# A change to a kernel

A Trainium2 kernel in Tile. Each change is traced through the code before it is run; then its result is given, and at the end why.

## The inputs

From the reference program:

~~~python
D_MODEL = 1024
BATCH = 1
SEQ = 1024
DEPTH = 1
CHUNK = 64
Q_BLOCK = 128
PLE_DIM = 256
FOX_HEADS = 8
FOX_HEAD_DIM = 64
FOX_WIDTH = FOX_HEADS * FOX_HEAD_DIM
RWKV_HEADS = 8
RWKV_HEAD_DIM = 64
RWKV_WIDTH = RWKV_HEADS * RWKV_HEAD_DIM
DECAY_LORA = 64
AAA_LORA = 64
GATE_LORA = 128
VRES_LORA = 32
D_FF = 2816
CONV_WIDTH = 3
N_BRANCH = 2
FOX_COLS = 3 * FOX_WIDTH + FOX_HEADS
RWKV_COLS = 3 * RWKV_WIDTH + DECAY_LORA + AAA_LORA + GATE_LORA
GATE_COLS = N_BRANCH * D_MODEL
N_IN = FOX_COLS + RWKV_COLS + GATE_COLS
RMS_EPS = 1e-6
GN_EPS = 64e-5
NEG_BIG = -1e30
kernel_name = "hybrid_fox_rwkv7_convffn_ple"
_first_inputs = setup_inputs
~~~

The reference program's inputs, by name, type and shape:

~~~text
x: float32 [1, 1024, 1024]
p: float32 [1, 1, 1024, 256]
g_mix: float32 [1, 1024]
w_in: float32 [1, 1024, 5384]
b_f: float32 [1, 8]
g_qnorm: float32 [1, 64]
g_knorm: float32 [1, 64]
mu_shift: float32 [1, 1792]
w_decay_up: float32 [1, 64, 512]
w0: float32 [1, 512]
w_aaa_up: float32 [1, 64, 512]
a0: float32 [1, 512]
w_gate_up: float32 [1, 128, 512]
k_k: float32 [1, 512]
k_a: float32 [1, 512]
r_k: float32 [1, 8, 64]
gn_g: float32 [1, 512]
gn_b: float32 [1, 512]
w_vres_down: float32 [0, 1024, 32]
w_vres_up: float32 [0, 32, 512]
v0: float32 [0, 512]
w_o_fox: float32 [1, 512, 1024]
w_o_rwkv: float32 [1, 512, 1024]
w_out: float32 [1, 1024, 1024]
g_ffn: float32 [1, 1024]
w_up: float32 [1, 1024, 5632]
conv_w: float32 [1, 3, 5632]
conv_b: float32 [1, 5632]
w_down: float32 [1, 2816, 1024]
g_ple: float32 [1, 1024]
w_ple_gate: float32 [1, 1024, 1024]
w_ple_up: float32 [1, 256, 1024]
~~~

## The kernel

This version passes the check below. Parts that the changes do not touch are left out, as marked.

~~~python
import numpy as np
import concourse.bass as bass
import concourse.tile as tile
from concourse import mybir
F32 = mybir.dt.float32
F32R = mybir.dt.float32r
BF16 = mybir.dt.bfloat16
AF = mybir.ActivationFunctionType
ALU = mybir.AluOpType
AX = mybir.AxisListType
PSUM = bass.MemoryType.PSUM
P = 128
T = 1024
D = 1024
NTB = T // P
NKB = D // P
C = 64
NC = T // C
HP = 4
DFF = 2816
NFB = DFF // P
RMS_EPS = 1e-6
GN_EPS = 64e-5
NEG = -1e30
EM05 = float(np.float32(np.exp(-0.5)))
O_Q, O_K, O_V, O_F = 0, 512, 1024, 1536
O_R = 1544
O_G = 1544 + 1792
(PC_MU, PC_A0, PC_KK, PC_KA, PC_RK, PC_GNG, PC_GNB, PC_QN, PC_KN) = (0, 14, 18, 22, 26, 30, 34, 38, 39)
PC_CW = 40
NPAR = 40 + 176
(X_V, X_GE, X_RE, X_GO, X_RO, X_R, X_BE, X_BO) = range(8)
NX = 8
def flat(gens):
    for g in gens:
        yield from g
def run(gen):
    for _ in gen:
        pass
def interleave(*parts):
    live = [[g, n, 0.0] for g, n in parts]
    while live:
        it = min(live, key=lambda e: e[2] / e[1])
        try:
            it[2] += next(it[0]) or 0.0
        except StopIteration:
            live.remove(it)
def merge(*gens):
    live = list(gens)
    while live:
        for g in list(live):
            try:
                yield next(g)
            except StopIteration:
                live.remove(g)
class Net:
    def __init__(self, tc, a, out, dbg=None):
        self.tc, self.nc, self.a, self.out = tc, tc.nc, a, out
        self.dbg = dbg or {}
        self.live = []
        self.wq = tc.nc.sync
    def dump(self, name, sb, idx=None):
        if name in self.dbg:
            d = self.dbg[name]
            self.nc.sync.dma_start(d if idx is None else d[idx], sb)
    def pool(self, name, bufs=1, space=None, side=None):
# ... lines 67 to 71 left out
        cm = self.tc.tile_pool(**kw)
        p = cm.__enter__()
        self.live.append(cm)
        def close():
            self.live.remove(cm)
            cm.__exit__(None, None, None)
        return p, close
    def consts(self, tmp):
        nc, a = self.nc, self.a
        cp = self.cp
        self.ident = cp.tile([P, P], F32, name="ident")
# ... lines 83 to 85 left out
        self.triu = cp.tile([P, P], F32, name="triu")
# ... lines 87 to 89 left out
        self.ones = cp.tile([P, P], F32, name="ones")
        nc.gpsimd.memset(self.ones, 1.0)
        self.bones = cp.tile([P, P], F32, name="bones")
# ... lines 93 to 95 left out
        self.ind2 = cp.tile([P, 2], F32, name="ind2")
        nc.vector.tensor_copy(self.ind2, self.bones[:, 0:128:64])
        self.tri = cp.tile([P, P], F32, name="tri")
        nc.vector.tensor_mul(self.tri, self.triu, self.bones)
        nc.vector.tensor_scalar(self.tri, self.tri, -EM05, None, op0=ALU.mult)
        self.smask = cp.tile([P, P], F32, name="smask")
# ... lines 102 to 109 left out
        cm = tmp.tile([P, P], F32, name="cm")
# ... lines 111 to 113 left out
        self.cmask = cp.tile([P, P], BF16, name="cmask")
        nc.vector.tensor_copy(self.cmask, cm)
        self.identb = cp.tile([P, P], BF16, name="identb")
        nc.vector.tensor_copy(self.identb, self.ident)
        self.par = cp.tile([P, NPAR], F32, name="par")
        self.omu = cp.tile([P, 14], F32, name="omu")
        self.oka = cp.tile([P, 4], F32, name="oka")
        self.qn8 = cp.tile([P, 1], F32, name="qn8")
        self.junk1 = cp.tile([P, 1], F32, name="junk1")
        nc.scalar.activation(self.junk1, self.ones[:, 0:1], AF.Sqrt)
        self.pend = cp.tile([P, HP, NC], F32, name="pend")
    def params(self, part, pool, psum):
        nc, a = self.nc, self.a
        at, n = ((0, 40), (40, 88), (128, 88))[part]
        rows = pool.tile([n, P], F32, name=f"rows{part}", tag=f"rows{part}", bufs=1)
# ... lines 129 to 136 left out
        elif part == 1:
            dma(rows, a["conv_w"][0:2, :].rearrange("j (n p) -> (j n) p", p=P))
        else:
            dma(rows[0:44, :], a["conv_w"][2:3, :].rearrange("j (n p) -> (j n) p", p=P))
            dma(rows[44:88, :], a["conv_b"].rearrange("(n p) -> n p", p=P))
        pt = psum.tile([P, 512], F32, name="ps", tag="ps")
        nc.tensor.transpose(pt[:, 0:n], rows, self.ident[0:n, 0:n])
        nc.vector.tensor_copy(self.par[:, at:at + n], pt[:, 0:n])
        if part == 0:
            nc.vector.tensor_scalar(self.omu, self.par[:, PC_MU:PC_MU + 14], -1.0, 1.0, op0=ALU.mult, op1=ALU.add)
            nc.vector.tensor_scalar(self.oka, self.par[:, PC_KA:PC_KA + 4], -1.0, 1.0, op0=ALU.mult, op1=ALU.add)
            nc.vector.tensor_scalar(self.qn8, self.par[:, PC_QN:PC_QN + 1], 0.125, None, op0=ALU.mult)
    def pc(self, at, j=0):
        return self.par[:, at + j:at + j + 1]
    def split(self, raw, H, L, eng=None):
        eng = eng or self.nc.vector
        n = raw.shape[1]
        parts = [(H, L, raw)]
        if len(raw.shape) == 3 and n * raw.shape[2] > 1024:
            parts = [(H[:, i:i + n // 2], L[:, i:i + n // 2], raw[:, i:i + n // 2]) for i in (0, n // 2)]
        for h, l, r in parts:
            self.nc.scalar.copy(h, r)
            eng.tensor_sub(l, r, h.bitcast(F32))
    def wload(self, src, pool=None, tag="w", bufs=None, eng=None, rbufs=None):
        nc, pool = self.nc, pool or self.wp
        k, n = src.shape[0] // P, src.shape[1]
        kw = {} if bufs is None else dict(bufs=bufs)
        raw = pool.tile([P, k, n], F32, name=tag + "r", tag=tag + "r", **(dict(bufs=rbufs) if rbufs else kw))
        self.wq.dma_start(raw, src.rearrange("(k p) n -> p k n", p=P))
        H = pool.tile([P, k, n], F32R, name=tag + "h", tag=tag + "h", **kw)
        L = pool.tile([P, k, n], F32R, name=tag + "l", tag=tag + "l", **kw)
        self.split(raw, H[:], L[:], eng)
        return H, L
    def mm3(self, ps, pairs):
        nc = self.nc
        n = len(pairs)
        for i, ((lh, ll), (rh, rl)) in enumerate(pairs):
            nc.tensor.matmul(ps, lhsT=lh, rhs=rh, start=(i == 0), stop=False)
            nc.tensor.matmul(ps, lhsT=lh, rhs=rl, start=False, stop=False)
            nc.tensor.matmul(ps, lhsT=ll, rhs=rh, start=False, stop=(i == n - 1))
    def gemmT(self, o, W, h):
        nc = self.nc
        (H, L), (hh, hl) = W, h
        for k in range(NKB):
            nc.tensor.matmul(o, lhsT=H[:, k, :], rhs=hh[:, k, :], start=(k == 0), stop=False)
            nc.tensor.matmul(o, lhsT=H[:, k, :], rhs=hl[:, k, :], start=False, stop=False)
            nc.tensor.matmul(o, lhsT=L[:, k, :], rhs=hh[:, k, :], start=False, stop=(k == NKB - 1))
            yield 0.65
    def rsqrt(self, y, m, tmp):
        nc = self.nc
        nc.scalar.activation(tmp, m, AF.Sqrt)
        nc.vector.reciprocal(y, tmp)
        nc.vector.tensor_mul(tmp, y, y)
        nc.vector.tensor_mul(tmp, tmp, m)
        nc.vector.tensor_scalar(tmp, tmp, -0.5, 1.5, op0=ALU.mult, op1=ALU.add)
        nc.vector.tensor_mul(y, y, tmp)
    def gain(self, name, g=None):
        if g is None:
            g = self.wp.tile([P, D], F32, name="wr", tag="wr")
        self.nc.sync.dma_start(g, self.a[name].rearrange("(o n) -> o n", o=1).broadcast_to([P, D]))
        return g
    def rms_scale(self, src, xn, stp):
        nc = self.nc
        st = stp.tile([P, 4], F32, name="nst", tag="nst", bufs=4)
        nc.scalar.activation(xn, src, AF.Square, accum_out=st[:, 0:1])
        nc.vector.tensor_scalar(st[:, 1:2], st[:, 0:1], 1.0 / D, RMS_EPS, op0=ALU.mult, op1=ALU.add)
        self.rsqrt(st[:, 2:3], st[:, 1:2], st[:, 3:4])
        return st[:, 2:3]
    def rmsT(self, tb, src, g, hT, xn, scale, pool=False):
        nc = self.nc
        if pool:
            nc.gpsimd.tensor_mul(xn, src, g)
            nc.vector.tensor_scalar(xn, xn, scale, None, op0=ALU.mult)
        else:
            nc.vector.scalar_tensor_tensor(xn, src, scale, g, op0=ALU.mult, op1=ALU.mult)
        self.turn(tb, xn, hT)
    def turn(self, tb, xn, hT):
        nc = self.nc
        hh, hl = hT[tb // 4]
        ts = slice((tb % 4) * P, (tb % 4) * P + P)
        for k4 in range(0, NKB, 4):
            ps = self.ps.tile([P, 512], F32, name="ps", tag="ps")
            for k in range(4):
                nc.tensor.transpose(ps[:, k * P:k * P + P], xn[:, (k4 + k) * P:(k4 + k) * P + P], self.ident)
            p3 = ps[:].rearrange("p (k t) -> p k t", t=P)
            nc.scalar.copy(hh[:, k4:k4 + 4, ts], p3)
            nc.vector.tensor_sub(hl[:, k4:k4 + 4, ts], p3, hh[:, k4:k4 + 4, ts].bitcast(F32))
    def norm_rows(self, tb, g, xn, stp):
        x = self.x1[tb]
        self.nc.vector.scalar_tensor_tensor(xn, x, self.rms_scale(x, xn, stp), g, op0=ALU.mult, op1=ALU.mult)
        return xn
    def norm(self, tb, g, hT, xn, stp):
        self.turn(tb, self.norm_rows(tb, g, xn, stp), hT)
    def htile(self, pool, name):
        return tuple(pool.tile([P, NKB, 512], F32R, name=name + x, tag=name + x, bufs=1) for x in "hl")
    def shift(self, ps, mi, zs):
        nc = self.nc
        nc.scalar.activation(zs, ps, AF.Copy, scale=self.omu[:, mi:mi + 1])
        nc.vector.scalar_tensor_tensor(zs[:, 1:T], ps[:, 0:T - 1], self.pc(PC_MU, mi), zs[:, 1:T],
                                       op0=ALU.mult, op1=ALU.add)
    def shifted(self, col, mi, zs):
        W = self.wload(self.a["w_in"][:, col:col + P])
        ps = self.zt.tile([P, T], F32, name="zt", tag="zt")
        for half in range(2):
            yield from self.gemmT(ps[:, half * 512:half * 512 + 512], W, self.hT[half])
        self.shift(ps, mi, zs)
    def lora(self, i, ps):
        nc, p0 = self.nc, self.p0
        if i == 0:
            self.dwT = p0.tile([65, T], F32, name="dwT")
            self.zda = p0.tile([P, T], F32, name="zda")
            nc.vector.memset(self.dwT[64:65, :], 1.0)
            self.shift(ps, 12, self.zda)
            nc.scalar.activation(self.dwT[0:64, :], self.zda[0:64, :], AF.Tanh)
        else:
            self.sdg = p0.tile([P, T], F32, name="sdg")
            self.shift(ps, 13, self.sdg)
            nc.scalar.activation(self.sdg, self.sdg, AF.Sigmoid)
    def lora_w(self):
        nc, a, p0 = self.nc, self.a, self.p0
        self.wd = p0.tile([65, 512], F32, name="wd")
        self.wa = p0.tile([P, 512], F32, name="wa")
        self.wg = p0.tile([P, 512], F32, name="wg")
# ... lines 260 to 271 left out
        self.yRd = [dt([P, T], F32, name=f"yRd{h}") for h in range(HP)]
        self.pud = dt([NTB, P, T], F32, name="pud")
        self.gBd = dt([NKB, P, T], F32, name="gBd")
        self.yFd = [dt([P, T], F32, name=f"yFd{h}") for h in range(HP)]
    def rwkv_pre(self, hp):
        nc, p1 = self.nc, self.p1
        t = lambda name, shape=(P, T), bufs=1: p1.tile(list(shape), F32, name=name, tag=name, bufs=bufs)
# ... lines 279 to 282 left out
        for half in range(2):
            cs = slice(half * 512, half * 512 + 512)
            ps = self.ps.tile([P, 512], F32, name="ps", tag="ps")
# ... lines 286 to 288 left out
        for half in range(2):
            ps = self.ps.tile([P, 512], F32, name="ps", tag="ps")
# ... lines 291 to 296 left out
        for half in range(2):
            cs = slice(half * 512, half * 512 + 512)
            ps = self.ps.tile([P, 512], F32, name="ps", tag="ps")
# ... lines 300 to 307 left out
        nps = self.ps.tile([P, 512], F32, name="ps", tag="ps")
        for tb in range(NTB):
            nc.tensor.matmul(nps[:, tb * 2:tb * 2 + 2], lhsT=sq[:, tb * P:tb * P + P], rhs=self.ind2,
                             start=True, stop=True)
        rn, rm, rt = t("rn", (P, 16)), t("rm", (P, 16)), t("rt", (P, 16))
        nc.vector.tensor_scalar(rm, nps[:, 0:16], 1e-24, None, op0=ALU.max)
        self.rsqrt(rn, rm, rt)
        rnb = t("tmp", bufs=2)
        nc.scalar.copy(rnb[:].rearrange("p (b d) -> p b d", d=64), rn[:].unsqueeze(2).broadcast_to([P, 16, 64]))
        kkn = t("kkn")
        for half in range(2):
            cs = slice(half * 512, half * 512 + 512)
            ps = self.ps.tile([P, 512], F32, name="ps", tag="ps")
# ... lines 321 to 325 left out
        AR = t("AR", (P, 2, NC, C))
        k3, P3 = kkn[:].rearrange("p (c t) -> p c t", t=C), Pi[:].rearrange("p (c t) -> p c t", t=C)
        nc.vector.scalar_tensor_tensor(AR[:, 0, :, 1:C], k3[:, :, 1:C], -1.0, P3[:, :, 0:C - 1], op0=ALU.mult, op1=ALU.mult)
        nc.vector.tensor_scalar(AR[:, 0, :, 0:1], k3[:, :, 0:1], -1.0, None, op0=ALU.mult)
        nc.vector.tensor_mul(AR[:, 1].rearrange("p c t -> p (c t)"), r, Pi)
        Xd = self.Xd[hp]
# ... lines 332 to 348 left out
        for half in range(2):
            cs = slice(half * 512, half * 512 + 512)
            ps = self.ps.tile([P, 512], F32, name="ps", tag="ps")
# ... lines 352 to 355 left out
        for half in range(2):
            ps = self.ps.tile([P, 512], F32, name="ps", tag="ps")
# ... lines 358 to 363 left out
        for half in range(2):
            cs = slice(half * 512, half * 512 + 512)
            ps = self.ps.tile([P, 512], F32, name="ps", tag="ps")
# ... lines 367 to 369 left out
        for g8 in range(2):
            c0 = g8 * 8
            cc = slice(c0, c0 + 8)
            for h in range(2):
                hr = (lo, hi)[h]
                sc = t("sc", (P, 2, 8, C), bufs=2)
                for g4 in range(2):
                    ps = self.ps.tile([P, 512], F32, name="ps", tag="ps")
# ... lines 378 to 386 left out
                if h == 0:
                    nc.sync.dma_start(Xd[hi, X_GE:X_GE + 2, cc, :], sc[hi])
                    nc.sync.dma_start(Xd[lo, X_RE, cc, :], sc[lo, 1])
                else:
                    nc.sync.dma_start(Xd[lo, X_GO:X_GO + 2, cc, :], sc[hi])
                    nc.sync.dma_start(Xd[hi, X_RO, cc, :], sc[lo, 1])
                yield 1.2
            bt = t("bt", (P, 2, 8, C), bufs=1)
            for g4 in range(2):
                ps = self.ps.tile([P, 512], F32, name="ps", tag="ps")
# ... lines 397 to 406 left out
    def tsolve(self, hp):
        nc, tp = self.nc, self.tp
        tA = tp.tile([P, 32, 32], F32, name="tA", tag="tA", bufs=1)
        tT = tp.tile([P, 16, 32], F32, name="tT", tag="tT", bufs=1)
        tX = tp.tile([P, 32, 16], F32, name="tX", tag="tX", bufs=1)
        tmp = tp.tile([P, 144], F32, name="tt", tag="tt", bufs=1)
# ... lines 413 to 437 left out
    def tmerge(self, hp, psum):
        nc, tp = self.nc, self.tp
        N = NC // 2
        Ad, Td, Ud, Wd = self.Ad[hp], self.Td[hp], self.Ud[hp], self.Wd[hp]
        rows = [slice(h * 64, h * 64 + 32) for h in range(2)]
        for half in range(2):
            M = tp.tile([P, 32, 32], F32, name="tA", tag="tA", bufs=1)[:].rearrange("p (n c) t -> p n c t", c=N)
            yS = tp.tile([P, 32, 16], F32, name="tX", tag="tX", bufs=1)
            yS = yS[:].rearrange("p a b -> p (a b)")[:, 0:N * 32].rearrange("p (c s) -> p c s", s=32)
            Ts = tp.tile([P, 16, 32], F32, name="tT", tag="tT", bufs=1)
# ... lines 448 to 463 left out
            for c in range(N):
                for r in rows:
                    nc.tensor.matmul(ps[r, 256 + c * 32:256 + c * 32 + 32], lhsT=yS[r, c, :], rhs=M[r, 2, c, :],
                                     start=True, stop=True)
            for h, r in enumerate(rows):
                nc.scalar.copy(Ts[r, 0:N].rearrange("p c t -> p (c t)"), ps[r, 256:512])
                nc.sync.dma_start(Wd[h, :, cs, :], Ts[r, 0:N])
            yield 2.0
    def tload(self, hp):
        nc, kp = self.nc, self.kp
        TT = kp.tile([P, NC, C], F32, name=f"TT{hp % 2}", tag=f"TT{hp % 2}", bufs=2)
        Td, Wd = self.Td[hp], self.Wd[hp]
        for h in range(2):
            r, r2, b = slice(h * 64, h * 64 + 32), slice(h * 64 + 32, h * 64 + 64), slice(h * 16, h * 16 + 16)
            nc.gpsimd.memset(TT[r2, :, 0:32], 0.0)
            nc.sync.dma_start(TT[r, :, 0:32], Td[0, b].rearrange("c s t -> s c t"))
            nc.sync.dma_start(TT[r2, :, 32:64], Td[1, b].rearrange("c s t -> s c t"))
            nc.sync.dma_start(TT[r, :, 32:64], Wd[h])
        return TT
    def chain(self, hps, side):
        nc, kp = self.nc, self.kp
# ... lines 485 to 488 left out
        def load(g):
            X = kp.tile([P, 2, NX + 3, G2, C], F32, name="X", tag="X", bufs=2)
            cs = slice(g * G2, g * G2 + G2)
            for i in two:
                Xd = self.Xd[hps[i]]
                nc.sync.dma_start(X[:, i, 2:NX + 1], Xd[:, 1:NX, cs, :])
                for r, k in ((lo, 0), (hi, NX + 1)):
                    nc.sync.dma_start(X[r, i, k:k + 2], Xd[r, 0:1, cs, :].broadcast_to([64, 2, G2, C]))
            for c in range(G2):
                Xs[g * G2 + c] = X[:, :, :, c, :]
        S = ((lo, NX + 1), (hi, 0))
        U = ((lo, NX + 2), (hi, 1))
# ... lines 501 to 506 left out
        at = lambda i, n: slice(n * 128 + i * 64, n * 128 + i * 64 + 64)
        for c in range(NC):
            if c % G2 == 0 and c + G2 < NC:
                load(c // G2 + 1)
            X = Xs[c]
            ch = self.chp.tile([P, 512], F32, name="ch", tag="ch")
            G = kp.tile([P, 128], F32, name="G", tag="G", bufs=1)
# ... lines 514 to 524 left out
            if c % 8 == 0:
                yps = [self.yp.tile([P, 512], F32, name="yps", tag="yps") for _ in two]
# ... lines 527 to 546 left out
    def rwkv_post(self, hp, half, yps):
        nc, kp = self.nc, self.kp
        t = lambda name, n=512: kp.tile([P, n], F32, name=name, tag=name, bufs=1)
        cs = slice(half * 512, half * 512 + 512)
# ... lines 551 to 558 left out
        ps = self.zp.tile([P, 512], F32, name="z", tag="z")
        nc.tensor.matmul(ps, lhsT=self.bones, rhs=y, start=True, stop=True)
# ... lines 561 to 563 left out
        vps = self.zp.tile([P, 512], F32, name="z", tag="z")
# ... lines 565 to 572 left out
        ps = self.zp.tile([P, 512], F32, name="z", tag="z")
# ... lines 574 to 583 left out
    def ft_(self, name, shape, bufs=1, dt=F32):
        return self.fp.tile(list(shape), dt, name=name, tag=name, bufs=bufs)
    def fox_w(self, hp):
        nc, a = self.nc, self.a
        t = lambda name, shape, dt=F32: self.fwp.tile(list(shape), dt, name=name, tag=name, bufs=1)
        WH, WL = t("fwh", (P, NKB, 392), F32R), t("fwl", (P, NKB, 392), F32R)
        for j, col in enumerate((O_Q, O_K, O_V)):
            raw = t("fwr", (P, NKB, P)) if j != 1 else self.gwp.tile([P, NKB, P], F32, name="gwr", tag="gwr", bufs=1)
            self.wq.dma_start(raw, a["w_in"][:, col + hp * P:col + hp * P + P].rearrange("(k p) n -> p k n", p=P))
            self.split(raw, WH[:, :, j * P:j * P + P], WL[:, :, j * P:j * P + P], nc.gpsimd if j == 1 else None)
        if hp == 0:
            rf = t("rf", (P, NKB, 8))
            self.wq.dma_start(rf, a["w_in"][:, O_F:O_F + 8].rearrange("(k p) n -> p k n", p=P))
            self.split(rf, WH[:, :, 384:392], WL[:, :, 384:392], nc.gpsimd)
        return WH, WL
    def fox_z(self, hp, W, res):
        nc, t = self.nc, self.ft_
        nf = 8 if hp == 0 else 0
        N = 384 + nf
        WH, WL = W
# ... lines 604 to 606 left out
        V = t("V", (P, NTB, 2, P), 2, F32R)
        res.extend((z, V))
        ft = t("ft", (P, NTB, 8)) if nf else None
        for tb in range(NTB):
            ps = self.zp.tile([P, 512], F32, name="z", tag="z")
            hh, hl = self.hT[tb // 4]
            ts = slice((tb % 4) * P, (tb % 4) * P + P)
            if tb == 0:
                for n, (hx, WX) in enumerate(((hh, WH), (hl, WH), (hh, WL))):
                    for k in range(NKB):
                        nc.tensor.matmul(ps[:, 0:N], lhsT=hx[:, k, ts], rhs=WX[:, k, 0:N], start=(n + k == 0),
                                         stop=(n + k == NKB + 1))
                    yield 1.3
            for k in range(NKB if tb else 0):
                o, f, l = ps[:, 0:N], k == 0, k == NKB - 1
                nc.tensor.matmul(o, lhsT=hh[:, k, ts], rhs=WH[:, k, 0:N], start=f, stop=False)
                nc.tensor.matmul(o, lhsT=hh[:, k, ts], rhs=WL[:, k, 0:N], start=False, stop=False)
                nc.tensor.matmul(o, lhsT=hl[:, k, ts], rhs=WH[:, k, 0:N], start=False, stop=l)
                if k % 2 == 1 and not l:
                    yield 0.98
            nc.scalar.copy(z[:, tb, :], ps[:, 0:256])
# ... lines 628 to 630 left out
            if nf:
                nc.scalar.copy(ft[:, tb, :], ps[:, 384:392])
            sq = t("sq", (P, 256), 2) if tb else sq0
            nc.scalar.activation(sq, ps[:, 0:256], AF.Square)
            nc.vector.tensor_reduce(ss[:, tb * 4:tb * 4 + 4], sq[:].rearrange("p (g d) -> p g d", d=64),
# ... lines 636 to 646 left out
    def fox_qk(self, z, res):
# ... lines 648 to 653 left out
        for half in range(2):
            cs = slice(half * 512, half * 512 + 512)
            pq = self.scp.tile([P, 512], F32, name="sc", tag="sc")
            for t4 in range(4):
                nc.tensor.transpose(pq[:, t4 * P:t4 * P + P], z[:, half * 4 + t4, 0:128], self.ident)
            for h, (own, oth) in enumerate(((lo, hi), (hi, lo))):
                nc.scalar.activation(q1[h][own, cs], pq[own], AF.Copy, scale=self.qn8[own])
                nc.vector.scalar_tensor_tensor(q1[h][oth, cs], pq[own], self.qn8[own], q1[h][own, cs].bitcast(F32),
                                               op0=ALU.mult, op1=ALU.subtract)
            yield 0.43
            pk = self.scp.tile([P, 512], F32, name="sc", tag="sc")
            for t4 in range(4):
                nc.tensor.transpose(pk[:, t4 * P:t4 * P + P], z[:, half * 4 + t4, 128:256], self.ident)
            for h, (own, oth) in enumerate(((lo, hi), (hi, lo))):
                g = self.par[own, PC_KN:PC_KN + 1]
                nc.scalar.activation(k1[h][own, cs], pk[own], AF.Copy, scale=g)
# ... lines 670 to 673 left out
    def fox_scores(self, h, g2, qk, cb, prs):
# ... lines 675 to 677 left out
        for i in (2 * g2, 2 * g2 + 1):
# ... lines 679 to 682 left out
            rb = t("rb", (P, 64), 4)
            prs.append((pr, rb))
            pieces = [(p0, min(nk, p0 + 512)) for p0 in range(0, nk, 512)]
            for n, (k0, k1e) in enumerate(pieces):
                ps = self.scp.tile([P, 512], F32, name="sc", tag="sc")
                o = ps[:, 0:k1e - k0]
                last = n == len(pieces) - 1
                nc.tensor.matmul(o, lhsT=q1[h][:, qs], rhs=k1[h][:, k0:k1e], start=True, stop=False)
                nc.tensor.matmul(o, lhsT=q1[h][own, qs], rhs=kl[own, k0:k1e], start=False, stop=not last)
                if last:
                    nc.tensor.matmul(ps[:, k1e - k0 - P:k1e - k0], lhsT=self.identb, rhs=self.cmask,
                                     start=False, stop=True)
                nc.vector.tensor_tensor_reduce(pr[:, k0:k1e], o, cb[:, k0:k1e], 1.0,
                                               -3e38 if n == 0 else st[:, n - 1:n], ALU.add, ALU.max,
                                               st[:, n:n + 1])
                if not last:
                    yield 0.43
            m = st[:, len(pieces) - 1:len(pieces)]
            nc.vector.tensor_scalar(st[:, 2:3], m, -1.0, None, op0=ALU.mult)
            nc.scalar.activation(pr[:, 0:nk], pr[:, 0:nk], AF.Exp, bias=st[:, 2:3], accum_out=st[:, 3:4])
            nc.vector.reciprocal(st[:, 4:5], st[:, 3:4])
            nc.gpsimd.tensor_copy(rb, st[:, 4:5].broadcast_to([P, 64]))
            yield (pieces[-1][1] - pieces[-1][0]) / 1200.0 + 0.06
    def fox_values(self, hp, h, g2, V, prs):
        nc, t = self.nc, self.ft_
        own = (slice(0, 64), slice(64, 128))[h]
        yps = self.pvp.tile([P, 512], F32, name="pv", tag="pv")
        nkb = 2 * g2 + 2
        def turn(m2):
            w = []
            ps = self.trp.tile([P, 512], F32, name="tr", tag="tr")
            col = 0
            for j in (2 * m2, 2 * m2 + 1):
                c0 = col
                for ii in range(2):
                    if j <= 2 * g2 + ii:
                        nc.tensor.transpose(ps[:, col:col + P], prs[ii][0][:, j * P:j * P + P], self.ident)
                        col += P
                w.append((j, c0, col))
            ph = t("ph", (P, 512), 2, F32R)
            pl = t("pl", (P, 512), 2, F32R)
            nc.scalar.copy(ph[:, 0:col], ps[:, 0:col])
            nc.vector.tensor_sub(pl[:, 0:col], ps[:, 0:col], ph[:, 0:col].bitcast(F32))
            return w, ph, pl
        nxt = turn(0)
        yield 0.43
# ... lines 729 to 749 left out
    def fox_att(self, hp, qk, V):
        before = None
        for h in range(2):
            cb = self.ft_("cb", (P, T), 2)
            self.nc.sync.dma_start(cb, self.cd[hp * 2 + h:hp * 2 + h + 1, :].broadcast_to([P, T]))
            for g2 in range(4):
                prs = []
                sc = self.fox_scores(h, g2, qk, cb, prs)
                if before is None:
                    yield from sc
                else:
                    yield from merge(sc, before)
                before = self.fox_values(hp, h, g2, V, prs)
        self.last = before
    def forget(self):
        nc, fp, ft = self.nc, self.fp, self.ft
        t = lambda name, shape: fp.tile(list(shape), F32, name=name, tag=name, bufs=1)
        bf = t("bf", (P, 8))
# ... lines 768 to 773 left out
        nc.scalar.activation(e, e, AF.Ln, bias=1.0)
        nc.vector.tensor_scalar(f2, f2, 0.0, None, op0=ALU.min)
        nc.vector.tensor_sub(f2, f2, e)
        pre = t("fpre", (P, NTB, 8))
        nc.vector.memset(pre[:, 0, :], 0.0)
        for tb in range(1, NTB):
# ... lines 780 to 782 left out
        ps = self.zp.tile([P, 512], F32, name="z", tag="z")
# ... lines 784 to 789 left out
        for half in range(2):
            pt = self.scp.tile([P, 512], F32, name="sc", tag="sc")
            for t4 in range(4):
                tb = half * 4 + t4
                nc.tensor.transpose(pt[0:8, t4 * P:t4 * P + P], c[:, tb * 8:tb * 8 + 8], self.ident)
            nc.scalar.copy(crow[:, half * 512:half * 512 + 512], pt[0:8, :])
        self.cd = self.tc.dram_tile([8, T], F32, name="cd")
        nc.sync.dma_start(self.cd, crow)
        self.dump("c", crow)
        yield 0.8
    def pools(self, *specs):
        made = [(at, *self.pool(at, bufs=n, space=PSUM)) for at, n in specs]
        for at, p, _ in made:
            setattr(self, at, p)
        return lambda: [c() for _, _, c in reversed(made)]
    def ysplit(self, src, hl, raws):
        for k in range(4):
            raw = raws()
            self.nc.sync.dma_start(raw, src[k])
            self.split(raw, hl[0][:, k, :], hl[1][:, k, :])
    def gate(self, br, j, sg, halves=(0, 1), mid=()):
        nc = self.nc
        col = O_G + br * D + j * P
        W = self.wload(self.a["w_in"][:, col:col + P])
        ps = self.zt.tile([P, T], F32, name="zt", tag="zt")
        for half in halves:
            yield from self.gemmT(ps[:, half * 512:half * 512 + 512], W, self.hT[half])
            yield from mid
            mid = ()
        nc.scalar.activation(sg, ps, AF.Sigmoid)
    def gate_early(self, j, zt=False, lag=0.0):
        nc = self.nc
        col = O_G + D + j * P
        W = self.wload(self.a["w_in"][:, col:col + P], pool=self.gwp, tag="gw", bufs=1)
        yield lag
        z = self.gwp.tile([P, T], F32, name="gz", tag="gz", bufs=1)
        if zt:
            pz = self.zt.tile([P, T], F32, name="zt", tag="zt")
        for half in range(2):
            cs = slice(half * 512, half * 512 + 512)
            ps = pz[:, cs] if zt else self.zp.tile([P, 512], F32, name="z", tag="z")
# ... lines 831 to 833 left out
    def branch_w(self, w, j):
        return (self.wload(self.a[w][:, j * P:j * P + P]), self.zt.tile([P, T], F32, name="zt", tag="zt"))
    def branch(self, Wps, ys):
        nc = self.nc
        (H, L), ps = Wps
        yh, yl = ys
        for half in range(2):
            cs = slice(half * 512, half * 512 + 512)
            for k in range(4):
                nc.tensor.matmul(ps[:, cs], lhsT=H[:, k, :], rhs=yh[:, k, cs], start=(k == 0), stop=False)
                nc.tensor.matmul(ps[:, cs], lhsT=H[:, k, :], rhs=yl[:, k, cs], start=False, stop=False)
                nc.tensor.matmul(ps[:, cs], lhsT=L[:, k, :], rhs=yh[:, k, cs], start=False, stop=(k == 3))
                yield 0.65
    def merge_fox(self, ys):
        yield from self.gate(0, 0, self.acc[0])
        for j in range(NKB):
            if j + 1 < NKB:
                yield from self.gate(0, j + 1, self.acc[j + 1])
            W = self.branch_w("w_o_fox", j)
            yield from self.branch(W, ys)
            self.nc.vector.tensor_mul(self.acc[j], self.acc[j], W[1])
    def merge_gates(self, gB, mid):
        for j in range(self.early, NKB):
            yield from self.gate(1, j, gB[j - self.early], *(((1, 0), mid) if j == NKB - 1 else ()))
    def merge_rwkv(self, j, gB, ps, mp):
        nc = self.nc
        H = mp.tile([P, T], F32R, name=f"mh{j}")
        L = mp.tile([P, T], F32R, name=f"ml{j}")
        n = 512 if j == NKB - 1 else T
        for c in range(0, T, n):
            cs = slice(c, c + n)
            nc.vector.tensor_mul(gB[j][:, cs], gB[j][:, cs], ps[:, cs])
            nc.vector.tensor_add(self.acc[j][:, cs], self.acc[j][:, cs], gB[j][:, cs])
            self.split(self.acc[j][:, cs], H[:, cs], L[:, cs])
        self.dump("merged", self.acc[j], j)
        return H, L
    def wout_w(self, ap, gp):
        nc = self.nc
        W = []
        for i in range(2):
            raw = gp.tile([P, 4, 256], F32, name=f"gB{i}", tag=f"gB{i}", bufs=1)
            nc.gpsimd.dma_start(raw, self.a["w_out"][i * 512:i * 512 + 512, 0:256].rearrange("(k p) n -> p k n", p=P))
            H, L = [ap.tile([P, 4, 256], F32, name=f"acc{j}", tag=f"acc{j}", bufs=1)[:].bitcast(F32R)
                    for j in (2 * i, 2 * i + 1)]
            self.split(raw, H, L)
            W += [(H[:, k, :], L[:, k, :]) for k in range(4)]
        return W
    def wout_next(self, q):
        H, L = self.wload(self.a["w_out"][:, q * 256:q * 256 + 256], pool=self.wo, tag="v", bufs=2, rbufs=1,
                          eng=self.nc.gpsimd)
        return [(H[:, k, :], L[:, k, :]) for k in range(NKB)]
    def wout(self, m, q, W, tb, pool):
        nc = self.nc
        cs = slice(q * 256, q * 256 + 256)
        ts = slice(tb * P, tb * P + P)
        ps = pool()[:, 0:256]
        self.mm3(ps, [((m[k][0][:, ts], m[k][1][:, ts]), W[k]) for k in range(NKB)])
        nc.vector.tensor_add(self.x1[tb][:, cs], self.x1[tb][:, cs], ps)
    def conv_w(self, fb):
        return self.wload(self.a["w_up"][:, fb * P:fb * P + P])
    def conv(self, ps, fb):
        nc = self.nc
        cw = lambda j: self.pc(PC_CW, j * 44 + fb)
        u = self.fp.tile([P, T], F32, name="uc", tag="uc", bufs=3)
        nc.scalar.activation(u, ps, AF.Identity, scale=cw(2), bias=self.pc(PC_CW + 132, fb))
        nc.vector.scalar_tensor_tensor(u[:, 1:T], ps[:, 0:T - 1], cw(1), u[:, 1:T], op0=ALU.mult, op1=ALU.add)
        nc.vector.scalar_tensor_tensor(u[:, 2:T], ps[:, 0:T - 2], cw(0), u[:, 2:T], op0=ALU.mult, op1=ALU.add)
        return u
    def down(self, ms, tb):
        ts = slice(tb * P, tb * P + P)
        for n in range(2):
            cs = slice(n * 512, n * 512 + 512)
            ps = self.ps.tile([P, 512], F32, name="ps", tag="ps")
            self.mm3(ps, [((mh[:, ts], ml[:, ts]), (W[0][:, cs], W[1][:, cs])) for (mh, ml), W in ms])
            self.nc.vector.tensor_add(self.x1[tb][:, cs], self.x1[tb][:, cs], ps)
    def ffn(self, hT, first):
        nc, a, fp = self.nc, self.a, self.fp
        GR = 2
        for f0 in range(0, NFB, GR):
            ms = []
            WH, WL = self.wload(a["w_down"][f0 * P:(f0 + GR) * P, :], pool=self.wo, tag="v", bufs=2, rbufs=1)
            for f in range(f0, f0 + GR):
                u = []
                for fb in (f, NFB + f):
                    if f == 0:
                        ps = first[fb // NFB]
                    else:
                        W = self.conv_w(fb)
                        ps = self.zt.tile([P, T], F32, name="zt", tag="zt")
                        for half in range(2):
                            run(self.gemmT(ps[:, half * 512:half * 512 + 512], W, hT[half]))
                    u.append(self.conv(ps, fb))
                if f == NFB - 1:
                    for tb in range(NTB):
                        self.down(before, tb)
                nc.scalar.activation(u[0], u[0], AF.Gelu_apprx_tanh)
                nc.vector.tensor_mul(u[0], u[0], u[1])
                mh = fp.tile([P, T], F32R, name="mh", tag="mh", bufs=3)
                ml = fp.tile([P, T], F32R, name="ml", tag="ml", bufs=3)
                self.split(u[0], mh[:], ml[:])
                ms.append(((mh, ml), (WH[:, f - f0, :], WL[:, f - f0, :])))
            if f0 + GR < NFB:
                if f0 + 2 * GR < NFB:
                    for tb in range(NTB):
                        self.down(ms, tb)
                else:
                    before = ms
        return ms
    def ple_p(self, pool, rows, pT):
        nc, a = self.nc, self.a
        pH, pL = [pool.tile([P, 2, T], F32R, name="hb" + x, tag="hb" + x, bufs=1) for x in "hl"]
        pT.extend((pH, pL))
        self.pu0 = self.wload(a["w_ple_up"][:, 0:512])
        for kb in range(2):
            pin = rows()[:].rearrange("p (b d) -> p b d", d=P)
            nc.sync.dma_start(pin, a["p"][:, kb * P:kb * P + P].rearrange("(b q) d -> q b d", q=P))
            ps = self.zt.tile([P, T], F32, name="zt", tag="zt")
            for tb in range(NTB):
                nc.tensor.transpose(ps[:, tb * P:tb * P + P], pin[:, tb, :], self.ident)
            nc.scalar.copy(pH[:, kb, :], ps)
            nc.vector.tensor_sub(pL[:, kb, :], ps, pH[:, kb, :].bitcast(F32))
            yield 0.9
    def ple_up(self, pH, pL, rows):
        nc, a = self.nc, self.a
        U = [self.pu0, self.wload(a["w_ple_up"][:, 512:1024])]
        for tb in range(NTB):
            ts = slice(tb * P, tb * P + P)
            ps = self.zt.tile([P, T], F32, name="zt", tag="zt")
            for i in range(2):
                self.mm3(ps[:, i * 512:i * 512 + 512],
                         [((pH[:, k, ts], pL[:, k, ts]), (U[i][0][:, k, :], U[i][1][:, k, :])) for k in range(2)])
                yield 1.28
            row = rows()
            nc.scalar.copy(row, ps)
            nc.sync.dma_start(self.pud[tb], row)
    def ple_w(self, q):
        return self.wload(self.a["w_ple_gate"][:, q * 256:q * 256 + 256], pool=self.wo, tag="v", bufs=2, rbufs=1)
    def ple(self, q, tb, hT, pu, W):
        nc = self.nc
        cs = slice(q * 256, q * 256 + 256)
        ts = slice(tb * P, tb * P + P)
        hh, hl = hT[tb // 4]
        t2 = slice((tb % 4) * P, (tb % 4) * P + P)
        pg = self.zt.tile([P, T], F32, name="zt", tag="zt")[:, 0:256]
        self.mm3(pg, [((hh[:, k, t2], hl[:, k, t2]), (W[0][:, k, :], W[1][:, k, :])) for k in range(NKB)])
        sg = self.ep.tile([P, 256], F32, name="sg", tag="sg", bufs=2)
        nc.scalar.activation(sg, pg, AF.Sigmoid)
        nc.vector.tensor_mul(sg, sg, pu[tb][:, cs])
        nc.vector.tensor_add(sg, sg, self.x1[tb][:, cs])
        (nc.gpsimd if q < 3 else nc.sync).dma_start(self.out[ts, cs], sg)
    def build(self, stop=99):
        self.body(stop)
        for cm in reversed(self.live):
            cm.__exit__(None, None, None)
    def body(self, stop):
        nc, a = self.nc, self.a
        self.cp, _ = self.pool("const")
        hA, close_hA = self.pool("hA")
        hB, close_hB = self.pool("hB")
        self.hT = [self.htile(hA, "ha"), self.htile(hB, "hb")]
        self.wp, close_wp = self.pool("w1", bufs=2, side="right")
        xp, close_x = self.pool("x0", side="left")
        self.consts(xp)
        close_ps = self.pools(("ps", 4), ("zt", 2))
        W, xs = [], []
        for tb in range(NTB):
            xt = xp.tile([P, D], F32, name="xt", tag="xt", bufs=NTB)
            nc.sync.dma_start(xt, a["x"][tb * P:tb * P + P, :])
            xs.append(xt)
            if tb == 1:
                g = xp.tile([P, D], F32, name="g")
                self.gain("g_mix", g)
        xn = {}
        def norm1(tbs):
            for tb in tbs:
                for t in range(tb, min(tb + 2, NTB)):
                    if t not in xn:
                        xn[t] = xp.tile([P, D], F32, name="nx", tag="nx", bufs=3)
                        xn[t] = xn[t], self.rms_scale(xs[t], xn[t], xp)
                self.rmsT(tb, xs[tb], g, self.hT, *xn[tb], tb % 2 == 1)
                yield 1.7
        run(norm1(range(0, 3)))
        W = [self.wload(a["w_in"][:, col:col + P]) for col in (O_R + 1536, O_R + 1664)]
        run(norm1(range(3, 4)))
        zl = [self.zt.tile([P, T], F32, name="zt", tag="zt") for _ in range(2)]
# ... lines 1019 to 1036 left out
        for hp in range(HP):
            side = [(self.tsolve(hp - 1), 40.0)] if hp else []
            if hp == HP - 1:
                side.append((self.gate_early(0, True, 35.0), 45.4))
            interleave((self.rwkv_pre(hp), 36.2), *side)
        close_ps()
# ... lines 1043 to 1046 left out
        self.fwp, close_fwp = self.pool("foxw", side="right")
        self.fp, close_fp = self.pool("fox", side="right")
        zV, qk = [], []
        self.tlag = 12.0
        z_tile = lambda: self.zp.tile([P, 512], F32, name="z", tag="z")
        interleave((self.fox_z(0, self.fox_w(0), zV), 31.5), (self.tsolve(HP - 1), 22.0))
        interleave((flat([[3.0], merge(self.forget(), self.fox_qk(zV[0], qk))]), 5.7), (self.gate_early(1), 10.4))
        for hp in range(HP):
            att = self.fox_att(hp, qk, zV[1])
            if hp + 1 < HP:
                zV, qk = [], []
                interleave((att, 23.0), (self.fox_z(hp + 1, self.fox_w(hp + 1), zV), 31.5),
                           *([(flat([self.tmerge(2 * hp - 2, z_tile), self.tmerge(2 * hp - 1, z_tile)]), 24.0)] if hp else []))
                interleave((merge(self.last, flat([[0.0] * 3, self.fox_qk(zV[0], qk)])), 6.0), (self.gate_early(hp + 2), 10.4))
            else:
                n = HP + 1
                interleave((att, 23.0), (flat([self.gate_early(j) for j in range(n, self.early)]),
# ... lines 1064 to 1074 left out
        def beside(gen, side):
            for cost in gen:
                yield cost
                if side:
                    try:
                        yield next(side[0])
                    except StopIteration:
                        side.pop(0)
        def chain():
            side = []
            for hps in ((0, 1), (2, 3)):
                yield from beside(self.chain(hps, side), side)
            yield from flat(side)
        yp, close_yp = self.pool("yF", side="right")
        ys = lambda pool, name: [pool.tile([P, 4, T], F32R, name=name + x, tag=name + x, bufs=1) for x in "hl"]
        yR = []
        def gates():
            yF = ys(yp, "yF")
            acc_tile = lambda j: ap.tile([P, T], F32, name=f"acc{j}", tag=f"acc{j}", bufs=1)
            rows = {j: acc_tile(j) for j in (4, 5, 0, 1, 6, 7, 2, 3)}
            self.ysplit(self.yFd, yF, iter([rows[j] for j in (4, 5, 6, 7)]).__next__)
            self.acc = [acc_tile(j) for j in range(NKB)]
            yield from self.merge_fox(yF)
            close_yp()
            self.gp, self.close_gp = self.pool("gB", side="right")
            gB_tile = lambda j: self.gp.tile([P, T], F32, name=f"gB{j}", tag=f"gB{j}", bufs=1)
            tiles = [gB_tile(j) for j in reversed(range(NKB))][::-1]
            self.gB = tiles[self.early:]
            turn = []
            def stage():
                turn.append(0)
                return gB_tile(len(turn) % 4 + 1)
            pT = []
            yield from self.merge_gates(self.gB, self.ple_p(hB, stage, pT))
# ... lines 1109 to 1113 left out
            for j in range(self.early):
                nc.sync.dma_start(self.gB[j], self.gBd[j])
                nc.scalar.activation(self.gB[j], self.gB[j], AF.Sigmoid)
        interleave((chain(), self.cw), (gates(), 125.0 + 10.4 * (NKB - self.early) + 22.3))
        gB, close_gp = self.gB, self.close_gp
        self.wq = nc.sync
        close_kp()
        close_hB()
        if stop == 2:
            return
        mp, close_mp = self.pool("m", side="left")
        close_ps()
        close_ps = self.pools(("ps", 2), ("zt", 3))
        m = []
        for j in range(NKB):
            W = self.branch_w("w_o_rwkv", j)
            run(self.branch(W, yR))
            m.append(self.merge_rwkv(j, gB, W[1], mp))
            if j == 3:
                W0 = self.wout_w(ap, self.gp)
        close_gp()
        close_ap()
        self.wo, _ = self.pool("wo", side="right")
        xp1, _ = self.pool("x1", side="right")
        self.x1 = [xp1.tile([P, D], F32, name=f"x1_{tb}") for tb in reversed(range(NTB))][::-1]
        W1 = self.wout_next(1)
        for cs in (slice(0, 256), slice(256, D)):
            for tb in range(NTB):
                nc.gpsimd.dma_start(self.x1[tb][:, cs], self.a["x"][tb * P:tb * P + P, cs])
        z_tile = lambda: self.zt.tile([P, T], F32, name="zt", tag="zt")
        s_tile = lambda: self.ps.tile([P, 512], F32, name="ps", tag="ps")
        for tb in range(NTB):
            self.wout(m, 0, W0, tb, (z_tile, s_tile)[tb % 2])
        W2 = self.wout_next(2)
        for tb in range(NTB):
            self.wout(m, 1, W1, tb, (z_tile, s_tile)[tb % 2])
        W3 = self.wout_next(3)
        hT = [self.htile(hA, "ha"), None]
        g = self.gain("g_ffn")
        tmp, _ = self.pool("nt", side="right")
        tmp2, close_tmp2 = self.pool("nt2", side="right")
        rows = lambda tb: self.norm_rows(tb, g, (tmp, tmp2)[tb % 2].tile([P, D], F32, name="nx", tag="nx", bufs=1), tmp)
        xn = []
        for tb in range(NTB + 3):
            if tb < NTB:
                self.wout(m, 2, W2, tb, z_tile)
            if tb >= 3:
                self.wout(m, 3, W3, tb - 3, z_tile)
                self.dump("x1", self.x1[tb - 3], tb - 3)
            if 5 <= tb <= 9:
                xn.append(rows(tb - 5))
            if 5 <= tb <= 8:
                self.turn(tb - 5, xn[tb - 5], hT)
        if stop == 4:
            return
        close_tmp2()
        close_mp()
        hB, _ = self.pool("h2", side="left")
        hT[1] = self.htile(hB, "hb")
        self.fp, _ = self.pool("ffn", side="left")
        self.ep, _ = self.pool("ple", side="left")
        def norm2():
            for tb in range(4, 8):
                if tb >= 5:
                    xn.append(self.norm_rows(tb, g, self.fp.tile([P, D], F32, name="uc", tag="uc", bufs=3), self.ep))
                self.turn(tb, xn[tb], hT)
                yield 1.7
        W = [self.conv_w(fb) for fb in (0, NFB)]
        first = [self.zt.tile([P, T], F32, name="zt", tag="zt") for _ in range(2)]
        interleave((flat([self.gemmT(first[i][:, 0:512], W[i], hT[0]) for i in range(2)]), 10.4), (norm2(), 6.8))
        for i in range(2):
            run(self.gemmT(first[i][:, 512:1024], W[i], hT[1]))
        ms = self.ffn(hT, first)
        pu = []
        for tb in range(NTB):
            tag = ("uc", "uc", "uc", "mh", "ml", "mh", "ml", "mh")[tb]
            pt = self.fp.tile([P, T], F32 if tag == "uc" else F32R, name=tag, tag=tag, bufs=3)
            pt = pt[:].bitcast(F32)
            nc.sync.dma_start(pt, self.pud[tb])
            pu.append(pt)
        g = self.gain("g_ple")
        W = self.ple_w(0)
        xn = self.wo.tile([P, 2, D], F32, name="vr", tag="vr", bufs=1)
        hT = [self.htile(hA, "ha"), self.htile(hB, "hb")]
        for i in range(NTB + 4):
            if i < NTB:
                self.down(ms, i)
                self.dump("x2", self.x1[i], i)
            if 0 <= i - 2 < NTB:
                self.norm(i - 2, g, hT, xn[:, i % 2, :], self.ep)
            if i >= NTB:
                self.ple(0, i - NTB, hT, pu, W)
        for q in range(4):
            Wn = self.ple_w(q + 1) if q < 3 else None
            for tb in range(0 if q else 4, NTB):
                self.ple(q, tb, hT, pu, W)
            W = Wn
_INS = ["x", "p", "g_mix", "w_in", "b_f", "g_qnorm", "g_knorm", "mu_shift", "w_decay_up", "w0", "w_aaa_up", "a0",
        "w_gate_up", "k_k", "k_a", "r_k", "gn_g", "gn_b", "w_o_fox", "w_o_rwkv", "w_out", "g_ffn", "w_up",
        "conv_w", "conv_b", "w_down", "g_ple", "w_ple_gate", "w_ple_up"]
def lay(inputs):
    out = {}
    for name in _INS:
        v = np.ascontiguousarray(inputs[name])
        if name == "p":
            v = v[0, 0]
        else:
            v = v[0]
        if name == "r_k":
            v = v.reshape(-1)
        out[name] = np.ascontiguousarray(v)
    return out
def kernel(**inputs):
    import concourse.bacc as bacc
    from concourse.bass_utils import run_bass_kernel_spmd
    arrays = lay(inputs)
    nc = bacc.Bacc("TRN2", target_bir_lowering=False, num_devices=1)
    aps = {n: nc.dram_tensor("in_" + n, v.shape, mybir.dt.from_np(v.dtype), kind="ExternalInput").ap()
           for n, v in arrays.items()}
    out = nc.dram_tensor("out_0", (T, D), F32, kind="ExternalOutput").ap()
    with tile.TileContext(nc) as tc:
        Net(tc, aps, out).build()
    r = run_bass_kernel_spmd(nc, [{"in_" + n: v for n, v in arrays.items()}], core_ids=[0])
    return np.asarray(r.results[0]["out_0"]).reshape(1, T, D)
~~~

## The check

Each version is built for the chip and then run in the instruction-level simulator with its race detector on. The run must end, and the outputs must be finite and agree with the reference within bounds. A version can fail by a data race, a semaphore race, a deadlock, NaN or inf, wrong values, a read of memory that it has not written, or a refusal by the build. The simulator fills memory that was never written with NaN and refuses most reads of bytes that still belong to an earlier tile. Tile gives a tile its slot at its first write; tiles of one tag take their slots in the order in which the code first writes them, while other ready work may be reordered; a deadlock over slots is found when the kernel is built.

## Change 1, to the kernel above

~~~diff
--- before.py
+++ after.py
@@ -899,13 +899,16 @@
         nc.vector.scalar_tensor_tensor(u[:, 1:T], ps[:, 0:T - 1], cw(1), u[:, 1:T], op0=ALU.mult, op1=ALU.add)
         nc.vector.scalar_tensor_tensor(u[:, 2:T], ps[:, 0:T - 2], cw(0), u[:, 2:T], op0=ALU.mult, op1=ALU.add)
         return u
-    def down(self, ms, tb):
+    def down(self, ms, tb, z=None):
         ts = slice(tb * P, tb * P + P)
         for n in range(2):
             cs = slice(n * 512, n * 512 + 512)
-            ps = self.ps.tile([P, 512], F32, name="ps", tag="ps")
+            ps = self.ps.tile([P, 512], F32, name="ps", tag="ps") if z is None else z[:, cs]
             self.mm3(ps, [((mh[:, ts], ml[:, ts]), (W[0][:, cs], W[1][:, cs])) for (mh, ml), W in ms])
-            self.nc.vector.tensor_add(self.x1[tb][:, cs], self.x1[tb][:, cs], ps)
+            if z is None:
+                self.nc.vector.tensor_add(self.x1[tb][:, cs], self.x1[tb][:, cs], ps)
+        if z is not None:
+            self.nc.vector.tensor_add(self.x1[tb], self.x1[tb], z)
     def ffn(self, hT, first):
         nc, a, fp = self.nc, self.a, self.fp
         GR = 2
@@ -923,9 +926,6 @@
                         for half in range(2):
                             run(self.gemmT(ps[:, half * 512:half * 512 + 512], W, hT[half]))
                     u.append(self.conv(ps, fb))
-                if f == NFB - 1:
-                    for tb in range(NTB):
-                        self.down(before, tb)
                 nc.scalar.activation(u[0], u[0], AF.Gelu_apprx_tanh)
                 nc.vector.tensor_mul(u[0], u[0], u[1])
                 mh = fp.tile([P, T], F32R, name="mh", tag="mh", bufs=3)
@@ -938,7 +938,7 @@
                         self.down(ms, tb)
                 else:
                     before = ms
-        return ms
+        return before + ms
     def ple_p(self, pool, rows, pT):
         nc, a = self.nc, self.a
         pH, pL = [pool.tile([P, 2, T], F32R, name="hb" + x, tag="hb" + x, bufs=1) for x in "hl"]
@@ -967,7 +967,14 @@
             nc.scalar.copy(row, ps)
             nc.sync.dma_start(self.pud[tb], row)
     def ple_w(self, q):
-        return self.wload(self.a["w_ple_gate"][:, q * 256:q * 256 + 256], pool=self.wo, tag="v", bufs=2, rbufs=1)
+        H, L = self.wload(self.a["w_ple_gate"][:, q * 256:q * 256 + 256], pool=self.wo, tag="v", bufs=2, rbufs=1)
+        return [(H[:, k, :], L[:, k, :]) for k in range(NKB)]
+    def ple_w0(self):
+        W = []
+        for i in range(2):
+            H, L = self.wload(self.a["w_ple_gate"][i * 512:i * 512 + 512, 0:256])
+            W += [(H[:, k, :], L[:, k, :]) for k in range(4)]
+        return W
     def ple(self, q, tb, hT, pu, W):
         nc = self.nc
         cs = slice(q * 256, q * 256 + 256)
@@ -975,7 +982,7 @@
         hh, hl = hT[tb // 4]
         t2 = slice((tb % 4) * P, (tb % 4) * P + P)
         pg = self.zt.tile([P, T], F32, name="zt", tag="zt")[:, 0:256]
-        self.mm3(pg, [((hh[:, k, t2], hl[:, k, t2]), (W[0][:, k, :], W[1][:, k, :])) for k in range(NKB)])
+        self.mm3(pg, [((hh[:, k, t2], hl[:, k, t2]), W[k]) for k in range(NKB)])
         sg = self.ep.tile([P, 256], F32, name="sg", tag="sg", bufs=2)
         nc.scalar.activation(sg, pg, AF.Sigmoid)
         nc.vector.tensor_mul(sg, sg, pu[tb][:, cs])
@@ -1192,12 +1199,12 @@
             nc.sync.dma_start(pt, self.pud[tb])
             pu.append(pt)
         g = self.gain("g_ple")
-        W = self.ple_w(0)
+        W = self.ple_w0()
         xn = self.wo.tile([P, 2, D], F32, name="vr", tag="vr", bufs=1)
         hT = [self.htile(hA, "ha"), self.htile(hB, "hb")]
         for i in range(NTB + 4):
             if i < NTB:
-                self.down(ms, i)
+                self.down(ms, i, None if i == 1 else z_tile())
                 self.dump("x2", self.x1[i], i)
             if 0 <= i - 2 < NTB:
                 self.norm(i - 2, g, hT, xn[:, i % 2, :], self.ep)
~~~

### Trace

1. The diff, hunk by hunk.
 - `down` takes an optional `z`. With it, both column halves go to `z[:, cs]` and one `tensor_add` over the full 1024 columns follows. This touches the PSUM tags `ps` and `zt`, and `x1[tb]`.
 - `ffn` loses the `if f == NFB - 1:` block, which ran `self.down(before, tb)` for eight `tb`. This touches the tags `mh`, `ml`, `vh`, `vl` and `ps`, and `x1`.
 - `ffn` returns `before + ms`, so a list of four entries instead of two.
 - `ple_w` returns a list of per-k pairs. A new `ple_w0` makes two `[P, 4, 256]` loads in `self.wp` (tags `wr`, `wh`, `wl`).
 - `ple` indexes `W[k]`.
 - In `body`, `W = self.ple_w0()`, and `self.down(ms, i, None if i == 1 else z_tile())`.

2. `down` with `z`: is each operand legal? `z_tile` in `body` is last bound to `lambda: self.zt.tile([P, T], F32, name="zt", tag="zt")`, before `ffn` runs, so `z` is `[128, 1024]` fp32, or 4096 bytes, two PSUM banks. `z[:, 0:512]` and `z[:, 512:1024]` are one bank each, so each matmul stays within one 2 KiB bank, and each `mm3` opens with `start=(i == 0)` in its own bank. The Trainium skill's PSUM page says a first matmul clears the written-bits of one bank only, so the second half does not disturb the first. The `tensor_add` has one PSUM input and one SBUF input, within the limit of one PSUM tensor for VectorE. Every byte of `z` is written by the two halves before the add reads it.

3. PSUM slots of `zt`: the pool has `("ps", 2), ("zt", 3)`, which makes 2 + 6 = 8 banks. In the tail, `i = 0` takes a `zt`, `i = 1` takes `ps` tiles, and `i = 2` takes a `zt`, followed by `turn` on `ps`. At `i = 8` to `11` `ple` takes `zt`. Each is released by its add or its Sigmoid, and no reader of a `zt` waits on a later `zt`. The PSUM tags close here.

4. The new `ple_w` and `ple` shapes: `wload` of `[1024, 256]` gives k = 8 and n = 256, so the list has NKB = 8 pairs of `[128, 256]`. `ple_w0` makes two loads of 512 rows, k = 4, 4 + 4 = 8 pairs. `W[k]` with k from 0 to 7 covers the same rows of `w_ple_gate` in the same order. The indices agree with the old `W[0][:, k, :]`.

5. Slots of `wp` (bufs=2): `[P, 4, 256]` is 4 KiB a partition, the same as `[P, 8, 128]`, so the tag does not grow. `gain("g_ple")` takes a `wr` slot and holds it through the norms. The raw tile of load 0 takes the other and is freed by its split; load 1 can then reuse it. `wh` and `wl` need two tiles each, with two slots, held until `ple(0, 7)`; no later `wh` is written. Taking slots from a free pool, this closes.

6. Slots of tag `v`: why does `ple_w0` leave the pool `wo`? `vh` and `vl` have two slots. The `w_down` weights of f0 = 18 and f0 = 20 are both read by the tail now, which fills both. `ple_w(1)` needs a slot only after the last `down`, and its `vr` waits for `xn`, freed by the last `turn`. Neither `down` nor `norm` reads `ple_w(1)`'s tiles, so there is no circle here.

7. The removed block and the `mh`/`ml` tiles. The lines are `mh = fp.tile([P, T], F32R, name="mh", tag="mh", bufs=3)` and the same for `ml`. The group loop by hand, NFB = 22, GR = 2:
 - f0 = 0: f = 0, 1 write two `mh`; then `f0 + 2 * GR = 4 < 22`, so eight `self.down(ms, tb)` run and release both.
 - f0 = 16: `16 + 4 = 20 < 22`, so `down` runs; mh16 and mh17 are released after it.
 - f0 = 18: `18 + 2 = 20 < 22`, but `18 + 4 = 22 < 22` is false, so `before = ms`, holding mh18 and mh19. No `down` is issued.
 - f0 = 20, f = 20: mh20 takes the third slot. Live: mh18, mh19, mh20.
 - f = 21: mh21 needs a fourth slot of three.

8. What freed a slot earlier? In the old code, at f = 21 and ahead of `fp.tile(... tag="mh")`, the removed lines ran `self.down(before, tb)` for tb 0 to 7. Those were the last readers of mh18 and mh19, so mh21 had a slot. In the new code the last readers of mh18 are the tail's `self.down(ms, i, ...)` with `ms = before + ms`, emitted after `ffn` has returned.

9. Could a tail `down` still finish with mh18 before mh21 is written? A slot is released only after all accessors of the tile are done, the tail's `down` for i = 7 among them. In `mm3` the pairs run in the order mh18, mh19, mh20, mh21 inside one accumulation, and for i = 0 the fourth pair reads `mh[:, ts]` of mh21. The first write of mh21 is `self.nc.scalar.copy(h, r)` in `self.split(u[0], mh[:], ml[:])`. That copy waits for the release of mh18, mh19 or mh20.

10. All three have the same last readers, the `down` of i = 7. Can i = 7's mh18 matmuls run while earlier ones wait? Even were PE work reordered between accumulations, every tb must read mh18. The open accumulations need PSUM: three `zt` and two `ps` tiles hold at most four blocks of rows with both halves, and each is freed only by an add that needs the mh21 products. So the reads of mh18 for all eight row blocks cannot complete before mh21 exists. The circle is mh21's write, the release of mh18, `down` of the later rows, a PSUM slot, `down` of the earlier rows, then mh21's write. `ml` has the same circle with its own three slots.

11. Could the pool have another slot? The later `pt = self.fp.tile(... tag=tag, bufs=3)` also names three for `mh` and `ml`, and `uc` is a different tag. Nothing enlarges `mh`. The `pu` tiles of tag `mh` come after mh21 and would only wait further.

12. The numbers themselves would have been right: `x1` receives the sum over blocks 18 to 21 in one accumulation, with nothing lost, and the `w_down` pairs travel with their `mh`. No added access is unordered. Those places offer no earlier failure.

13. Weighing: the one fault is that four `mh` (and four `ml`) tiles must be live in three slots, because the block that retired mh18 and mh19 before f = 21 is gone. It does not depend on data or schedule, and slot allocation meets it when the kernel is built. The forecast is a deadlock over slots at mh21. Left-out lines such as those of `fox_z` or `chain` do not bear on it.

Verdict before the run: it deadlocks (chance of passing: 3 in 100).

### Result

The version deadlocked.

~~~text
DeadlockException: Deadlock detected!
Tile mh_14728 (needed by I-14730, InstTensorCopy from kernel.py::158) is waiting for a slot of tag 'mh' (without tag= or offset=, a tile's tag is its name) of pool 'ffn' (bufs=3); all of that tag's slots are held by mh_14348, mh_14472, mh_14604.
Tile uc_14736 (needed by I-14737, InstDMACopy from kernel.py::1199) is waiting for a slot of tag 'uc' (without tag= or offset=, a tile's tag is its name) of pool 'ffn' (bufs=3); all of that tag's slots are held by uc_14663, uc_14732, uc_14734.
Tile zt_14921 (needed by I-14922, InstMatmult from kernel.py::174) is waiting for a slot of tag 'zt' (without tag= or offset=, a tile's tag is its name) of pool 'zt' (bufs=3); all of that tag's slots are held by zt_14767, zt_14821, zt_14871.
If the tiles on a line above must be live at the same time, raise bufs= for their tag or give some of them another tag.
  line 1241, in kernel: with tile.TileContext(nc) as tc:
~~~

## Trying a fix

Step 7 found this fault, with step 10's circle: mh_14728 is block 21's `mh`, and mh_14348, mh_14472 and mh_14604 are blocks 18, 19 and 20. Block 21 needs other slots for `mh` and `ml`; tags `wh` and `wl` have the size and dtype, without more SBUF.

~~~diff
--- before.py
+++ after.py
@@ -929,6 +929,9 @@
                 nc.scalar.activation(u[0], u[0], AF.Gelu_apprx_tanh)
                 nc.vector.tensor_mul(u[0], u[0], u[1])
-                mh = fp.tile([P, T], F32R, name="mh", tag="mh", bufs=3)
-                ml = fp.tile([P, T], F32R, name="ml", tag="ml", bufs=3)
+                if f == NFB - 1:
+                    mh, ml = [self.wp.tile([P, T], F32R, name=n, tag=n) for n in ("wh", "wl")]
+                else:
+                    mh = fp.tile([P, T], F32R, name="mh", tag="mh", bufs=3)
+                    ml = fp.tile([P, T], F32R, name="ml", tag="ml", bufs=3)
                 self.split(u[0], mh[:], ml[:])
                 ms.append(((mh, ml), (WH[:, f - f0, :], WL[:, f - f0, :])))
~~~

Block 21's pair takes slots freed by the last `conv_w` weights once their matmuls end, so every tail `down` has its operands. Each tile is 4 KiB a partition, as before, so the space total stays. The second load of `ple_w0` now waits in `wh` and `wl` for the last `down`, which does not read it; only `ple` does. The waiting `uc` and `zt` tiles follow the same circle. A hidden circle is the small remaining risk. Chance of passing: 90 in 100.

The patched version passed the check.

The pass confirms that four pairs can stay live until the tail and that the values are within bounds; it was not run on a chip. The patch cures the fault and keeps the single accumulation over blocks 18 to 21. It gives up an overlap: the `wh` and `wl` tiles of the second load in `ple_w0` now wait for the last `down`. No other printed place needs the same mending.

## Why change 1 failed

Tile frees a slot only after the last access to its tile, since a release depends on all accessors of the tile. So when every slot of a tag is held, the write that waits for one is stuck if the release of each of them needs, directly or through other waits, the tile that this write makes. Before the change, the `self.down(before, tb)` loop at `f == NFB - 1` protected `bufs=3`: it was the last reader of blocks 18 and 19, and it needed nothing of block 21.

On a chip. The build stops while the instructions are being ordered, so no program exists and nothing reaches a chip.

The trace in hindsight. The forecast was right. Steps 7 to 10 decided it. The message prints the held slots and the waiting write for `mh`; who still reads those tiles comes from the code. Its three held `zt` tiles fit step 10's count, likely those of i = 0, 2 and 3. Step 3's closure of the PSUM tags does not stand: the `zt` wait is a link of step 10's circle, since the adds that would free a `zt` wait for mh21, and mh21 waits for the later rows' `down`, which needs a `zt`. The `ml` circle of step 10 follows from the code but is not named in the message.

The values claimed in step 12 were first run in the patched version, which keeps the four-pair accumulation and passed. Step 5's account of `wh` and `wl` holds for the change as made; in the patched version block 21 also takes a slot of each, ahead of `ple_w0`. No second fault appeared.

To carry over. When a change moves the last reader of a tagged tile to a later point, count the tiles of that tag live at each later first write against `bufs`, and check whether the moved reader needs the tile that waits, itself or through other work that it waits for.
